# A change to a kernel

A Trainium2 kernel in raw Bass. Each change is traced through the code before it is run; then its result is given, and at the end why.

## The inputs

From the reference program:

~~~python
D_MODEL = 1024
BATCH = 1
SEQ = 256
DEPTH = 2
HEAD_DIM = 64
N_HEAD_SLOTS = D_MODEL // HEAD_DIM
MIX_WIDTH = N_HEAD_SLOTS * HEAD_DIM
HEADS_PER_MIXER = N_HEAD_SLOTS // 2
KV_HEADS = 2
GROUP = HEADS_PER_MIXER // KV_HEADS
HQ = HEADS_PER_MIXER * HEAD_DIM
KVW = KV_HEADS * HEAD_DIM
Q_BLOCK = 128
NSA_CMP_LEN = 32
NSA_CMP_STRIDE = 16
NSA_SEL_LEN = 64
NSA_SEL_TOP = 8
NSA_WINDOW = 512
NSA_FORCE = 1e4
SWA_WINDOW = 128
MOBA_BLOCK = 256
MOBA_TOP = 3
MOBA_Q_CHUNK = 32
REL_BUCKETS = 32
REL_MAX_DIST = 128
D_FF = ((8 * D_MODEL // 3 + 255) // 256) * 256
RMS_EPS = 1e-6
NEG = -1e30
AB_WIDTH = HQ + 6 * KVW + 3 * HEADS_PER_MIXER + HQ + 2 * KVW
CD_WIDTH = HQ + 2 * KVW + 3 * HQ
N_EVEN = (DEPTH + 1) // 2
N_ODD = DEPTH // 2
DEPTH_2 = 1
MIX_WIDTH_2 = D_MODEL
ATTN_WIDTH = MIX_WIDTH_2 // 2
N_Q_HEADS = ATTN_WIDTH // HEAD_DIM
N_KV_HEADS = 2
KV_WIDTH = N_KV_HEADS * HEAD_DIM
TOK_WIDTH = MIX_WIDTH_2 - ATTN_WIDTH
N_TOK_HEADS = TOK_WIDTH // HEAD_DIM
CHUNK = 128
def setup_inputs(seed=0):
    out = dict(first_inputs(seed))
    for name, value in second_inputs(seed + 1).items():
        if name != "x":
            out[name + "_2"] = value
    return out
def setup_inputs(seed=0):
    import zlib
    import numpy as np
    out = dict(_drawn_inputs(seed))
    spreads = {}
    factors = {'swa_sinks': 8.0,
     'b_ada_2': 5.744,
     'g_norm1_2': 5.083,
     'g_q_2': 8.0,
     'g_k_2': 8.0,
     'g_tok_v_2': 8.0,
     'b_s_2': 8.0,
     'g_attn_out_2': 7.397,
     'g_tok_out_2': 7.247,
     'g_norm2_2': 5.274,
     'b_conv_2': 8.0}
    for name, (base, spread) in spreads.items():
        noise = np.random.default_rng([zlib.crc32(name.encode()), seed]).standard_normal(out[name].shape)
        drawn = base * np.exp(spread * noise) if base else spread * noise
        out[name] = __import__('jax').numpy.asarray(drawn.astype(out[name].dtype))
    for name, factor in factors.items():
        out[name] = (out[name] * factor).astype(out[name].dtype)
    return out
~~~

## The kernel

This version passes the check below. Parts that the changes do not touch are left out, as marked.

~~~python
import math
from contextlib import ExitStack
import numpy as np
import concourse.bass as bass
from concourse import mybir
F32 = mybir.dt.float32
F32R = mybir.dt.float32r
ALU = mybir.AluOpType
ACT = mybir.ActivationFunctionType
AX = mybir.AxisListType.X
P = 128
D = 1024
# ... lines 13 to 18 left out
FF = 2816
FT = FF // P
# ... lines 21 to 24 left out
UW = 1024
COPIES = 16
RING = 6
MW = 3 * D
HW = S + 2
AB_UNITS, CD_UNITS, SB_UNITS = 24, 26, 22
FFN_UNITS = 3 * FT
BASE = {}
_p = 0
for _name, _n in (("ab", AB_UNITS), ("f0", FFN_UNITS), ("cd", CD_UNITS), ("f1", FFN_UNITS),
                  ("sb", SB_UNITS), ("f2", FFN_UNITS)):
    BASE[_name] = _p
    _p += _n
N_UNITS = _p
CONST = {}
# ... lines 40 to 47 left out
PARAM = {}
_c = 0
for _name, _n in (("c", KT), ("modb", 6 * 24), ("normw", 11 * KT), ("relblock", 32),
                  ("sinks", H), ("wga", KT * 24), ("pe", CLEN), ("gout", 8), ("gqk", 2),
                  ("gtokv", HD), ("conv", FT * 8), ("bs", 4 * P)):
# ... lines 53 to 76 left out
def shape_constants():
    c = np.zeros((P, CONST_COLS), np.float32)
    def put(name, a):
        at, n = CONST[name]
        a = np.asarray(a, np.float32).reshape(a.shape[0], -1)
        assert a.shape[1] == n, name
        c[:a.shape[0], at:at + n] = a
# ... lines 84 to 127 left out
class Count:
# ... lines 129 to 136 left out
    def enter(self, i, per):
        self.i, self.per, self.first = i, per, self.n
    def leave(self, turns):
        assert self.n - self.first == self.per, (self.n - self.first, self.per)
        self.n = self.first + turns * self.per
        self.i = None
def build_program(nc, A):
    with ExitStack() as ctx:
# ... lines 145 to 151 left out
        raw = sb("raw", [P, RING, UW])
        wH = sb("wH", [P, RING, UW], F32R)
        wL = sb("wL", [P, RING, UW], F32R)
# ... lines 155 to 198 left out
        def const(name, rows=P):
            at, n = CONST[name]
            return con[0:rows, at:at + n]
        def param(name, rows=P):
            at, n = PARAM[name]
            return par[0:rows, at:at + n]
# ... lines 205 to 220 left out
        raw_full = [sem(f"raw_full{i}") for i in range(RING)]
# ... lines 222 to 333 left out
        NUNITS = {"cd": CD_UNITS, "sb": SB_UNITS}
# ... lines 335 to 388 left out
        def gu_banks(phase, t):
            return (bank[t] if phase == "f0" and t < 2 else bank[4 + t % 2]), bank[7 - t % 2]
# ... lines 391 to 410 left out
        TILE0 = {"f0": 0, "f1": FT, "f2": 2 * FT}
# ... lines 412 to 419 left out
        proj_flat = proj[:, :, :].rearrange("p a b -> p (a b)")
        start_slots = [raw[:, 4, :], raw[:, 5, :], modbuf[:, 0, :], modbuf[:, 1, :], modbuf[:, 2, :], modbuf[:, 3, :],
                       vt[:, :, :, :].rearrange("p q a b -> p (q a b)")[:, 0:D], proj_flat[:, 0:D], proj_flat[:, D:2 * D],
                       strips_flat[:, D:2 * D], strips_flat[:, 2 * D:3 * D], strips_flat[:, 3 * D:4 * D],
                       sn[:, :, :].rearrange("p a b -> p (a b)"), pr[:, :, :].rearrange("p a b -> p (a b)"),
                       modbuf[:, 0, :], modbuf[:, 2, :]]
        ON_VECTOR = [n for n in range(2 * KT) if n not in ON_TENSOR]
        def job_value(d):
            if d < JOBS_END["ab"]:
                return 16 * ((d - JOBS_END["start"]) // 2 + 1)
            return 16 * ((d - JOBS_END["ab"]) // 4 + 1)
        def job_buffer(d):
            if d < JOBS_END["start"]:
                q = ON_VECTOR[d]
                return start_slots[q], start_full[q], 16
            if d < JOBS_END["ab"]:
                n = (d - JOBS_END["start"]) % 2
                return modbuf[:, n, :], mod_full[n], job_value(d)
            n = (d - JOBS_END["ab"]) % 4
            return modbuf[:, n, :], job_full[n], job_value(d)
        def cls(p):
            return p % 3, p // 3 + 1
        def wait_unit(eng, p):
            c, n = cls(p)
            eng.wait_ge(unit_used[c], n)
        Y_UNIT = {"cd": BASE["cd"] + 18, "sb": BASE["sb"] + 14}
        FIDX = {"ab": 0, "f0": 1, "f1": 2, "f2": 3}
        def wait_y(eng, phase, b):
            if phase in Y_UNIT:
                wait_unit(eng, Y_UNIT[phase] + (2 * b + 1 if phase == "cd" else 4 + b))
            elif b < 3:
# ... lines 451 to 456 stand in the diff
            return pr[:, b - 2, :] if n > 0 and b >= 2 else sq[:, b % 2, :]
        def wait_mods(eng, m, *parts):
            eng.wait_ge(mod_used, max(JOBS_DONE[m, part] for part in parts))
        block = ctx.enter_context(nc.Block())
        @block.sync
        def _(sp):
            def load_unit(p):
                if p >= N_UNITS:
                    return
                c, n = cls(p)
                slot = p % RING
                if p >= RING:
                    sp.wait_ge(lo_ready[c], n - 2)
                sp.dma_start(raw[:, slot, :], A["weights"][p]).then_inc(raw_full[slot], 16)
            def load_job(d):
                if d >= JOBS_END["ab"] + 4:
                    sp.wait_ge(mod_used, d - 3)
                elif d >= JOBS_END["start"] + 2:
                    sp.wait_ge(mod_used, d - 1)
                dst, landed, _ = job_buffer(d)
                sp.dma_start(dst, A["mods"][d + len(ON_TENSOR)]).then_inc(landed, 16)
            def load_start_job(q):
                if q >= 14:
                    sp.wait_ge(mod_used, ON_VECTOR.index((2, 4)[q - 14]) + 1)
                sp.dma_start(start_slots[q], A["mods"][q]).then_inc(start_full[q], 16)
            class Cursor:
                job = JOBS_END["start"]
            def jobs_upto(n):
                while Cursor.job < n:
                    load_job(Cursor.job)
                    Cursor.job += 1
# ... lines 488 to 496 left out
            load_unit(0)
            load_start_job(2)
            load_start_job(3)
            load_unit(1)
# ... lines 501 to 503 left out
            load_start_job(6)
            load_start_job(7)
            load_unit(2)
            for q in (8, 9, 10, 11, 12, 13, 15, 14):
                load_start_job(q)
            load_unit(3)
            sp.dma_start(hot_cmp, A["hot_cmp"]).then_inc(hot_landed, 16)
            for p in range(4, RING):
                load_unit(p)
            sp.dma_start(par[:, PARAM_FIRST:], A["params"][:, PARAM_FIRST:]).then_inc(par_landed, 16)
            for p in range(6, 8):
                load_unit(p)
            sp.wait_ge(h_ready, KT)
            for g in range(G):
                sp.dma_start(cw[g * HD:(g + 1) * HD], A["cmp_w"][0]).then_inc(cw_landed, 16)
            for p in range(8, 12):
                load_unit(p)
            jobs_upto(JOBS_END["start"] + 2)
            sp.wait_ge(misc_psum, misc["bc"] + 1)
            for n in range(2):
                for g in range(G):
                    sp.dma_start(cw_values[n][g * HD:(g + 1) * HD],
                                 A["cmp_w"][1][:, n * CLEN // 2:(n + 1) * CLEN // 2]).then_inc(cw_landed, 16)
            for p in range(12, 14):
                load_unit(p)
            for s in range(AB_STEPS):
                if s == 6:
                    sp.dma_start(con[:, CONST_FIRST:], A["consts"][:, CONST_FIRST:]).then_inc(con_landed, 16)
                for e in AB_FILL[s]:
                    load_unit(e + RING)
                jobs_upto(ab_jobs(s))
            def ffn(phase):
# ... lines 536 to 561 stand in the diff
                sp.wait_ge(out_ready, b + 1)
                sp.dma_start(A["out"][:, 2 * b:2 * b + 2, :], tt[:, 2 * b:2 * b + 2, :]).then_inc(out_stored, 16)
            sp.wait_ge(out_stored, 64)
        @block.gpsimd
        def _(pool):
            nc.gpsimd.memset(kc[:, :, :], 0.0).then_inc(kc_zero, 1)
            nc.gpsimd.memset(epst[:, :], EPS).then_inc(eps_ready, 1)
            pool.wait_ge(table_out, 16)
            pool.wait_ge(h_ready, KT)
            for a in (0, 4, 1, 5, 2, 6, 3, 7):
                diag = bass.AP(A["table"].tensor, 2 * (P - 1 - a),
                               [[8 * 1024 - 2 * 8, COPIES], [1024, 8], [1, 2 * S]])
                pool.dma_start(strips[a:P:8].rearrange("p a s j -> p a (s j)"), diag).then_inc(strips_landed, 16)
        @block.scalar
        def _(act):
            chain = Count(act_done)
            def link(ins):
                chain.inc(ins)
                act.wait_ge(chain.sem, chain.now())
            class Cursor:
                at = 0
            hi = Cursor()
            def split_high(p, i=None):
                c, n = cls(p)
                slot = p % RING
                if i is None:
                    act.wait_ge(raw_full[slot], 16 * (p // RING + 1))
                    if p >= RING:
                        act.wait_ge(unit_used[c], n - 2)
                else:
                    act.wait_ge(raw_full[slot], i * 16 + 16 * (p // RING + 1))
                    act.wait_ge(unit_used[c], i * 2 + (n - 2))
                nc.scalar.activation(wH[:, slot, :], raw[:, slot, :], ACT.Copy).then_inc(hi_ready[c], 1)
            def split_upto(n):
                while hi.at < min(n, N_UNITS):
                    split_high(hi.at)
                    hi.at += 1
# ... lines 599 to 633 left out
            def raw_a(a, base):
# ... lines 635 to 641 left out
                split_upto(base + RING)
# ... lines 643 to 646 left out
                norm_rstd(n)
            def take_proj(phase, e, dst, scale=1.0, func=ACT.Copy):
                wait_unit(act, BASE[phase] + e)
                nc.scalar.activation(dst, proj_bank(phase, e)[:, 0:S], func, scale=scale).then_inc(proj_done, 1)
            def unit_column(phase, e, scale=1.0):
                wait_unit(act, BASE[phase] + e)
                nc.scalar.activation(ucol[:, e % 2:e % 2 + 1], proj_bank(phase, e)[:, S:S + 1], ACT.Copy,
                                     scale=scale).then_inc(ucol_ready, 1)
                split_upto(BASE[phase] + min(e + 6, NUNITS[phase] + 5 if phase == "cd" else 16))
                act.wait_ge(ucol_ready, SCALED0[phase] + e + 1)
                act.wait_ge(unit_scaled, SCALED0[phase] + e + 1)
            def finish_unit(phase, e, dst, func=ACT.Identity):
                nc.scalar.activation(dst, dst, func, bias=ucol[:, e % 2:e % 2 + 1]).then_inc(proj_done, 1)
            def exp_rows(a, buf, src_banks=None):
                act.wait_ge(neg_ready, a + 1)
                if src_banks is None:
                    cuts = ((0, P), (P, 3 * P))
                else:
                    cuts = ((0, S), (S, 2 * S))
                for q, (lo, up) in enumerate(cuts):
                    src = sn[:, buf, lo:up] if src_banks is None else src_banks[:, lo:up]
                    last = nc.scalar.activation(pr[:, buf, lo:up], src, ACT.Exp, bias=nm[:, a, q:q + 1],
                                                scale=-1.0, accum_out=sm[:, a, q:q + 1])
                last.then_inc(prob_ready, 1)
            def oT_high(o0, n=4):
                for b in range(n):
                    act.wait_ge(oT_psum, o0 + b + 1)
                    nc.scalar.activation(hH[:, 2 * b:2 * b + 2, 0:S], bank[4 + b][:, :].rearrange("p (k s) -> p k s", k=2),
                                         ACT.Copy).then_inc(oTH_ready, 1)
            def ffn(phase, norm, a):
                base = BASE[phase]
                g0 = TILE0[phase]
# ... lines 679 to 686 stand in the diff
                    last.then_inc(col_ready, 1)
                    act.wait_ge(col_ready, at(g0 + t + 1, 2))
                    if phase != "f2":
                        act.wait_ge(g_scaled, at(g0 + t + 1, 2))
                        nc.scalar.activation(sn[:, t % 2, 0:S], sn[:, t % 2, 0:S], ACT.Silu,
                                             bias=fcol[:, t % 2, 0:1]).then_inc(silu_ready, 1)
                        split_high(nxt, i)
                    else:
                        row = conv[:, t] if i is None else conv[:, bass.ds(i * 2 + t, 1)].rearrange("p o c -> p (o c)")
                        act.wait_ge(gu_scaled, at(g0 + t + 1, 2))
                        for n in range(2):
                            z = sq[:, t % 2, n * S:(n + 1) * S]
                            last = nc.scalar.activation(z, z, ACT.Identity, bias=fcol[:, t % 2, n:n + 1])
                        last.then_inc(z_ready, 1)
                        act.wait_ge(z_ready, at(t + 1, 2))
                        for n in range(2):
                            last = nc.scalar.activation(pr[:, t % 2, n * S:(n + 1) * S], sq[:, t % 2, n * S:(n + 1) * S],
# ... lines 704 to 723 stand in the diff
                with act.Fori(0, 7) as i:
                    step(2, i)
# ... lines 726 to 735 stand in the diff
                nc.scalar.preload_act_table_set("natural_log_exp_and_others")
                if norm is not None:
                    norm_b(norm, phase)
            nc.scalar.preload_act_table_set("natural_log_exp_and_others")
            act.wait_ge(par_landed, 16)
            act.wait_ge(eps_ready, 1)
            norm_a(0)
            first_high(0)
            split_upto(2)
            first_high(1)
            nc.scalar.activation(gwH[:, :, :].rearrange("p k n -> p (k n)"), param("wga"),
                                 ACT.Copy).then_inc(gw_ready, 1)
            first_high(2)
            split_upto(3)
            first_high(3)
            act.wait_ge(misc_psum, misc["table"] + 1)
            for n in range(2):
                nc.scalar.activation(pt[:, n, :], bank[n][:, :], ACT.Copy).then_inc(misc_taken if n else table_half, 1)
            act.wait_ge(table_half, 1)
            act.wait_ge(misc_taken, misc["table"] + 1)
            act.dma_start(A["table"], pt[:, :, :].rearrange("p a b -> p (a b)")).then_inc(table_out, 16)
            for k in range(4, KT):
                first_high(k)
            def ab_exp(b):
                src, dst = ab_neg_tile(b), ab_prob_tile(b)
                act.wait_ge(neg_ready, b + 1)
                if b >= 4:
                    act.wait_ge(pt_psum, b - 3)
                for q, (lo, up) in enumerate(((0, P), (P, 3 * P))):
                    last = nc.scalar.activation(dst[:, lo:up], src[:, lo:up], ACT.Exp, bias=nm[:, b, q:q + 1],
                                                scale=-1.0, accum_out=sm[:, b, q:q + 1])
# ... lines 767 to 838 left out
            raw_a(1, BASE["f0"])
            ffn("f0", 1, 2)
            raw_a(2, BASE["cd"])
            base = BASE["cd"]
            end = base + CD_UNITS
# ... lines 844 to 868 left out
            raw_a(3, BASE["f1"])
            ffn("f1", 3, 4)
            raw_a(4, BASE["sb"])
            base = BASE["sb"]
            end = base + SB_UNITS
# ... lines 874 to 978 left out
            split_upto(end + RING)
# ... lines 980 to 983 left out
        def _(dve):
# ... lines 985 to 988 left out
            class Cursor:
                at = 0
                job = 0
            lo = Cursor()
            V = nc.vector
            def split_low(p, i=None):
                c, n = cls(p)
                slot = p % RING
                dve.wait_ge(hi_ready[c], n if i is None else i * 2 + n)
                V.tensor_tensor(wL[:, slot, :], raw[:, slot, :], wH[:, slot, :].bitcast(F32),
                                ALU.subtract).then_inc(lo_ready[c], 1)
            def split_upto(n):
                while lo.at < min(n, N_UNITS):
                    split_low(lo.at)
                    lo.at += 1
            def do_job(d):
# ... lines 1005 to 1015 left out
                elif part == GATE and m < 4:
# ... lines 1017 to 1020 left out
            def jobs_upto(n):
                while lo.job < n:
                    do_job(lo.job)
                    lo.job += 1
# ... lines 1025 to 1049 left out
            def norm_b(i, m, a, base):
# ... lines 1051 to 1073 left out
                split_upto(base + RING)
# ... lines 1075 to 1098 left out
            def neg_scores(a, which, first=3e38):
# ... lines 1100 to 1103 left out
                V.tensor_tensor_reduce(sn[:, slot_of(a), 0:P], bk[:, 0:P], strip(which, slice(P, S)), 1.0, first,
                                       ALU.add, ALU.min, nm[:, a, 0:1])
                V.tensor_tensor_reduce(sn[:, slot_of(a), P:3 * P], bk[:, P:3 * P], strip(which), 1.0, first,
# ... lines 1107 to 1109 left out
                if a >= 2:
                    dve.wait_ge(pv_done, slot_freed(a))
                V.tensor_copy(pt[:, slot_of(a), 0:width], bank[6 + slot_of(a)][:, 0:width]).then_inc(pt_ready, 1)
            def row_factor(a0, gate):
                if a0 == 24:
                    sums = sm[:, a0:a0 + H, :].rearrange("p (i b) q -> p b i q", b=2)
                    link(V.reciprocal(rg[:, 4:8, :], sums[:, 0]))
                    link(V.reciprocal(rg[:, 0:4, :], sums[:, 1]))
                else:
                    link(V.reciprocal(rg[:, :, :], sm[:, a0:a0 + H, :]))
                if gate is not None:
                    gates = gt[:, :, :].rearrange("p q (h j) -> p j h q", j=3)[:, gate]
                    link(V.tensor_tensor(rg[:, :, :], rg[:, :, :], gates, ALU.mult))
            def take_o(j, a0, col, signal=None):
                dve.wait_ge(pv_done, a0 + H)
                for q in range(QT):
                    dst = otok[:, q, col:col + 512].rearrange("p (h d) -> p h d", d=HD)
                    src = bank[2 * (j % 2) + q][:, :].rearrange("p (h d) -> p h d", d=HD)
                    ins = V.tensor_tensor(dst, src, bcast(rg[:, :, q:q + 1], [P, H, HD]), ALU.mult)
                    if q == QT - 1 and signal is not None:
                        ins.then_inc(signal, 1)
                    else:
                        link(ins)
            def oT_low(o0):
                for b in range(4):
                    dve.wait_ge(oTH_ready, o0 + b + 1)
                    V.tensor_tensor(hL[:, 2 * b:2 * b + 2, 0:S], bank[4 + b][:, :].rearrange("p (k s) -> p k s", k=2),
                                    hH[:, 2 * b:2 * b + 2, 0:S].bitcast(F32), ALU.subtract).then_inc(oT_ready, 1)
            def ffn(phase, m):
                base = BASE[phase]
                g0 = TILE0[phase]
                def job(n, t):
# ... lines 1142 to 1148 stand in the diff
                    gate_bank, up_bank = gu_banks(phase, t)
                    if phase != "f2":
                        V.tensor_tensor(sn[:, t % 2, 0:S], gate_bank[:, 0:S], rstd[:, :], ALU.mult).then_inc(g_scaled, 1)
                        V.tensor_tensor(pr[:, t % 2, 0:S], up_bank[:, 0:S], rstd[:, :], ALU.mult).then_inc(gu_scaled, 1)
                        job(0, t)
                        dve.wait_ge(gu_scaled, g0 + t + 1)
                        dve.wait_ge(silu_ready, g0 + t + 1)
                        V.scalar_tensor_tensor(out=sn[:, t % 2, S:2 * S], in0=pr[:, t % 2, 0:S],
                                               scalar=fcol[:, t % 2, 1:2], in1=sn[:, t % 2, 0:S],
                                               op0=ALU.add, op1=ALU.mult).then_inc(af_ready, 1)
                        split_low(nxt)
# ... lines 1160 to 1167 stand in the diff
                            z = sq[:, t % 2, n * S:(n + 1) * S]
                            dst = pr[:, t % 2, n * S:(n + 1) * S]
                            chain.inc(V.scalar_tensor_tensor(out=dst[:, 1:S], in0=z[:, 0:S - 1],
                                                             scalar=row[:, 4 * n:4 * n + 1], in1=dst[:, 1:S],
                                                             op0=ALU.mult, op1=ALU.add))
                        dve.wait_ge(chain.sem, chain.now())
                        for n in range(2):
                            z = sq[:, t % 2, n * S:(n + 1) * S]
                            dst = pr[:, t % 2, n * S:(n + 1) * S]
                            ins = V.scalar_tensor_tensor(out=dst[:, 0:S - 1], in0=z[:, 1:S],
                                                         scalar=row[:, 4 * n + 2:4 * n + 3], in1=dst[:, 0:S - 1],
                                                         op0=ALU.mult, op1=ALU.add)
                        ins.then_inc(conv_ready, 1)
                        if nxt < N_UNITS:
                            split_low(nxt)
                        dve.wait_ge(conv_ready, t + 1)
# ... lines 1184 to 1190 stand in the diff
                                    ALU.subtract).then_inc(aL_ready, 1)
                    if phase != "f2":
# ... lines 1193 to 1206 stand in the diff
            V.scalar_tensor_tensor(out=sc1[:, 0:4, :], in0=modb[:, 0:4, KT:2 * KT], scalar=1.0, in1=nw[:, :, 0],
                                   op0=ALU.add, op1=ALU.mult)
            V.scalar_tensor_tensor(out=sc1[:, 4:6, :], in0=modb[:, 4:6, KT:2 * KT], scalar=1.0, in1=normw[:, 8:10, :],
                                   op0=ALU.add, op1=ALU.mult)
            V.tensor_tensor(gw1[:, 0:4, :], modb[:, 0:4, 2 * KT:24], nw[:, :, 1], ALU.mult)
            V.tensor_copy(gw1[:, 4:6, :], modb[:, 4:6, 2 * KT:24])
            link(V.tensor_copy(mv[:, :, :], modb[:, :, 0:KT]))
            def first_rows(k):
                dve.wait_ge(mod_used, ON_VECTOR.index(2 * k) + 1)
                V.scalar_tensor_tensor(out=tt[:, k, :], in0=x[:, k, :], scalar=sc1[:, 0, k:k + 1],
                                       in1=rstd[:, :], op0=ALU.mult, op1=ALU.mult).then_inc(hf_ready, 1)
            def first_low(k):
                dve.wait_ge(hH_ready, k + 1)
                V.scalar_tensor_tensor(out=hL[:, k, 0:S], in0=tt[:, k, :], scalar=mv[:, 0, k:k + 1],
                                       in1=hH[:, k, 0:S].bitcast(F32), op0=ALU.add, op1=ALU.subtract
                                       ).then_inc(h_ready, 1)
            jobs_upto(2)
            dve.wait_ge(rstd_ready, 1)
            first_rows(0)
            split_upto(1)
            first_low(0)
            jobs_upto(3)
            first_rows(1)
            split_upto(2)
            jobs_upto(4)
            first_low(1)
            jobs_upto(5)
            first_rows(2)
            jobs_upto(6)
            dve.wait_ge(gw_ready, 1)
            V.tensor_tensor(gwL[:, :, :].rearrange("p k n -> p (k n)"), param("wga"),
                            gwH[:, :, :].rearrange("p k n -> p (k n)").bitcast(F32), ALU.subtract).then_inc(gw_ready, 1)
# ... lines 1239 to 1271 left out
            def ab_neg(b):
                h, dst = ab_head(b), ab_neg_tile(b)
                which, first = (h, 3e38) if b < 16 else (8 + h, nsink[:, h:h + 1])
# ... lines 1275 to 1278 left out
                V.tensor_tensor_reduce(dst[:, 0:P], bk[:, 0:P], strip(which, slice(P, S)), 1.0, first,
                                       ALU.add, ALU.min, nm[:, b, 0:1])
                V.tensor_tensor_reduce(dst[:, P:3 * P], bk[:, P:3 * P], strip(which), 1.0, first,
# ... lines 1282 to 1368 left out
            norm_b(0, 0, 1, BASE["f0"])
            ffn("f0", 1)
            norm_b(1, 1, 2, BASE["cd"])
            base = BASE["cd"]
            end = base + CD_UNITS
# ... lines 1374 to 1423 left out
            for e in range(18, CD_UNITS):
# ... lines 1425 to 1427 left out
            norm_b(2, 2, 3, BASE["f1"])
            ffn("f1", 3)
            norm_b(3, 3, 4, BASE["sb"])
            base = BASE["sb"]
            end = base + SB_UNITS
# ... lines 1433 to 1583 left out
        def _(pe):
            mm = nc.tensor.matmul
            def unit_ready(p, i=None):
                c, n = cls(p)
# ... lines 1588 to 1611 left out
            def project(phase, e):
                p = BASE[phase] + e
# ... lines 1614 to 1616 left out
                slot = p % RING
# ... lines 1618 to 1623 left out
            def first_units(p0, outs, a):
# ... lines 1625 to 1627 left out
                for k in range(KT):
                    pe.wait_ge(h_ready, KT * a + k + 1)
                    cols = slice(k * P, (k + 1) * P)
                    for e, out in outs.items():
                        slot = (p0 + e) % RING
# ... lines 1633 to 1650 left out
            def y_unit(phase, m, p):
                unit_ready(p)
                slot = p % RING
# ... lines 1654 to 1662 left out
            def token_out(i, p):
                unit_ready(p)
                pe.wait_ge(oT_ready, OT0 + i // 2 + 1)
                slot = p % RING
# ... lines 1667 to 1671 left out
            def attention_out(b, p):
                unit_ready(p)
                slot = p % RING
# ... lines 1675 to 1688 left out
                    last = nc.tensor.transpose(bank[6 + slot_of(a)][:, n * P:(n + 1) * P], pr[:, slot_of(a), n * P:(n + 1) * P],
                                               ident)
                last.then_inc(pt_psum, 1)
            def pv(a, h, j, vcol):
                pe.wait_ge(pt_ready, a + 1)
                g = h // 4
                v = [vt[:, kt, vcol, g * HD:(g + 1) * HD] for kt in range(QT)]
                o = [bank[2 * (j % 2) + q][:, h * HD:(h + 1) * HD] for q in range(QT)]
                w = pt[:, slot_of(a), :]
                mm(o[0], w[:, 0:P], v[0], start=True, stop=True, skip_group_check=True)
                mm(o[1], w[:, P:2 * P], v[0], start=True, stop=False, skip_group_check=True)
                mm(o[1], w[:, 2 * P:3 * P], v[1], start=False, stop=True, skip_group_check=True).then_inc(pv_done, 1)
            def turn_otok(phase_n):
                pe.wait_ge(otok_ready, phase_n)
                for b in range(4):
                    for n in range(2):
                        for q in range(QT):
                            f = 2 * b + n
                            last = nc.tensor.transpose(bank[4 + b][:, n * S + q * P:n * S + (q + 1) * P],
                                                       otok[:, q, f * P:(f + 1) * P], ident)
                    last.then_inc(oT_psum, 1)
            def keep_clock(bk, n):
                for _ in range(n):
                    mm(bk[:, 384:512], ident, ones, start=True, stop=True, skip_group_check=True)
            def ffn(phase, a):
                base = BASE[phase]
                g0 = TILE0[phase]
                def gate_up(t, i=None):
                    def at(n, per):
                        return n if i is None else i * per + n
                    if t >= 2:
                        pe.wait_ge(gu_scaled, at(g0 + t - 1, 2))
# ... lines 1721 to 1727 stand in the diff
                        slot = p % RING
                        H3 = wH[:, slot, :].rearrange("p (k n) -> p k n", k=KT)
                        L3 = wL[:, slot, :].rearrange("p (k n) -> p k n", k=KT)
                        for k in range(KT):
# ... lines 1732 to 1738 stand in the diff
                    if phase == "f0" and t == 0:
                        pe.wait_ge(gu_scaled, g0 + 2)
                    for m in range(KT):
                        out = bank[m // 2][:, (m % 2) * S:(m % 2 + 1) * S]
                        last = three(out, wH[:, slot, m * P:(m + 1) * P], wL[:, slot, m * P:(m + 1) * P],
                                     aH[:, t % 2, :], aL[:, t % 2, :], t == 0 and m % 2 == 0, t == FT - 1)
                        if t == FT - 1 and m in (1, 3, 5):
                            last.then_inc(y_ready, 1)
# ... lines 1747 to 1753 stand in the diff
                    gate_up(t)
                    down(t - 2)
                with pe.Fori(0, 6) as i:
                    gate_up(4, i)
                    down(2, i)
                    gate_up(5, i)
                    down(3, i)
                for t in range(16, FT):
                    gate_up(t)
                    down(t - 2)
                down(FT - 2)
                down(FT - 1)
            def scores(a, h, qtile, ktile):
                r = slice((h // 4) * HD, (h // 4 + 1) * HD)
                q, k = proj[r, qtile + h % 4, :], proj[r, ktile, :]
                bk = bank[4 + slot_of(a)]
                mm(bk[:, 0:P], q[:, 0:P], k[:, 0:P], start=True, stop=True, skip_group_check=True)
                mm(bk[:, P:3 * P], q[:, P:2 * P], k, start=True, stop=True,
                   skip_group_check=True).then_inc(scores_psum, 1)
            pe.wait_ge(par_landed, 16)
            def shift_product(q):
                k = MODS[q][1]
                pe.wait_ge(start_full[q], 16)
                for n in range(KT):
                    last = mm(bank[7][:, k * HD:(k + 1) * HD], start_slots[q][:, n * P:(n + 1) * P],
                              bcast(cvec[:, n:n + 1], [P, HD]), start=(n == 0), stop=(n == KT - 1),
                              skip_group_check=True)
                last.then_inc(shift_psum, 1)
            def first_products(e, ks):
                if ks[0] == 0:
                    unit_ready(e)
                for k in ks:
# ... lines 1786 to 1840 left out
            def ab_project(e):
# ... lines 1842 to 1845 left out
                slot = e % RING
# ... lines 1847 to 1887 left out
            def ab_turn(b):
# ... lines 1889 to 1892 left out
                elif b >= 2:
# ... lines 1894 to 1898 left out
            def ab_pv(s):
                t, _, _, vcol = ab_heads(s)
                f = t if s < 8 else 4 + t
                first = s >= 8 or s % 2 == 0
# ... lines 1903 to 1906 left out
                if first and f >= 2:
                    pe.wait_ge(fT_ready, f - 1 if f < 4 else f)
                cols = [slice(i * HD, (i + 1) * HD) for i in range(2)]
                for i in range(2):
                    mm(o[cols[i], 0:S], vt[:, 0, vcol, cols[i]], pt[:, i, 0:S], start=first, stop=False,
# ... lines 1912 to 1921 left out
            def ab_out(e):
# ... lines 1923 to 1929 left out
                slot = e % RING
# ... lines 1931 to 2016 left out
            base = BASE["cd"]
            for e in range(18):
# ... lines 2019 to 2026 left out
                elif e >= 3:
# ... lines 2028 to 2152 left out
            base = BASE["sb"]
# ... lines 2154 to 2208 left out
def kernel(**inputs):
# ... lines 2210 to 2214 left out
    units = np.zeros((N_UNITS, P, UW), np.float32)
    def columns(at, w, cols):
        for n in range(len(cols) // P):
            sel = w[:, cols[n * P:(n + 1) * P]]
            units[at + n] = sel.reshape(KT, P, P).transpose(1, 0, 2).reshape(P, UW)
        return at + len(cols) // P
    r = np.arange
    w = a["w_in_ab"][0]
    cuts = dict(zip(("qa", "kc", "vc", "ks", "vs", "kw", "vw", "ga", "qb", "kb", "vb"),
                    np.cumsum([0, 512, 128, 128, 128, 128, 128, 128, 24, 512, 128])))
    p = BASE["ab"]
    for name in ("kc", "vc", "ks", "vs", "vw", "vb", "kw"):
        p = columns(p, w, cuts[name] + r(P))
    p = columns(p, w, cuts["qa"] + paired)
    p = columns(p, w, cuts["kb"] + r(P))
    p = columns(p, w, cuts["qb"] + paired)
    rows = a["w_out_ab"][0][np.concatenate([paired, 512 + paired])]
    units[p:p + KT] = rows.reshape(KT, P, D)
    wga = w[:, cuts["ga"]:cuts["ga"] + 24]
    w = a["w_in_cd"][0]
    p = columns(BASE["cd"], w, paired)
    p = columns(p, w, 512 + r(P))
    p = columns(p, w, 768 + r(1024))
    p = columns(p, w, 640 + r(P))
    p = columns(p, w, 1792 + r(512))
    columns(p, a["w_out_cd"][0], r(D))
    w = a["w_in_2"][0]
    p = columns(BASE["sb"], w, 1280 + r(512))
    p = columns(p, w, 768 + r(512))
    p = columns(p, w, 512 + r(P))
    p = columns(p, w, paired[0:P])
    p = columns(p, w, 640 + r(P))
    p = columns(p, w, paired[P:])
    w = a["w_out_2"][0]
    units[p:p + 4] = w[512:].reshape(4, P, D)
    for b in range(4):
        units[p + 4 + b] = w[:512, 256 * b:256 * (b + 1)].reshape(4, P, 256).transpose(1, 0, 2).reshape(P, UW)
# ... lines 2252 to 2260 stand in the diff
    def put(name, v, rows=P, at=0):
        c0 = PARAM[name][0] + at
        params[:rows, c0:c0 + v.shape[1]] = v
    put("c", tiles(a["c"][0]))
    for m in range(4):
        put("modb", tiles(a["mod_b"][m // 2, m % 2]), at=24 * m)
    put("modb", tiles(a["b_ada_2"][0]), at=96)
    put("normw", tiles(a["norm_w"].reshape(-1)))
    put("normw", tiles(a["g_norm1_2"][0]), at=64)
    put("normw", tiles(a["g_norm2_2"][0]), at=72)
    put("normw", tiles(a["g_final_2"]), at=80)
    put("gout", tiles(a["g_attn_out_2"][0]))
    put("gout", tiles(a["g_tok_out_2"][0]), at=4)
    put("gqk", np.tile(a["g_q_2"][0], 2)[:, None])
    put("gqk", np.tile(a["g_k_2"][0], 2)[:, None], at=1)
    put("gtokv", np.tile(a["g_tok_v_2"], (P, 1)))
    put("sinks", np.tile(a["swa_sinks"], (P, 1)))
    put("pe", np.tile(a["nsa_cmp_pe"][0].T, (2, 1)))
    put("wga", wga.reshape(KT, P, 24).transpose(1, 0, 2).reshape(P, -1))
    cw = np.concatenate([a["w_conv_2"][0], a["b_conv_2"]], 0)
    cw = cw.reshape(4, 2, FT, P).transpose(3, 2, 1, 0)
    put("conv", cw.reshape(P, -1))
    bs = a["b_s_2"][0].reshape(4, 2, P)
    put("bs", np.repeat(bs.transpose(1, 0, 2), HD, 0).reshape(P, -1))
    blk = np.zeros((4, REL, 4, H), np.float32)
    for n in range(4):
        blk[n, :, n, :] = a["rel_table"][:, :H]
    put("relblock", blk.reshape(P, 32))
    matrices = [*a["mod_w"].reshape(4, D, MW), a["w_ada_2"][0][:, 0:MW], a["w_ada_2"][0][:, MW:]]
    mods = np.zeros((len(MODS), P, D), np.float32)
    for n, (m, j) in enumerate(MODS):
        cols = matrices[m][:, j * P:(j + 1) * P]
# ... lines 2293 to 2297 left out
    arrays = {
        "weights": units,
# ... lines 2300 to 2318 left out
~~~

## The check

Each version is built for the chip and then run in the instruction-level simulator with its race detector on. The run must end, and the outputs must be finite and agree with the reference within bounds. A version can fail by a data race, a semaphore race, a deadlock, NaN or inf, wrong values, a read of memory that it has not written, or a refusal by the build. The simulator fills memory that was never written with NaN and refuses most reads of bytes that still belong to an earlier tile. The race detector takes semaphore waits and drains, with what follows from them, as order. Queue order serves between TensorE's matmuls and transposes, except in the row-tile case below; on another engine it does not order a compute instruction's write after an earlier compute instruction's read, whatever the distance. It also counts as data races, when nothing orders them, two engines on one PSUM bank and 32-partition quadrant, reads included; two matmuls from different row tiles of one tiling mode into one bank and quadrant; and two Pool instructions in which different Q7 cores both read or both write the same 16 partitions, the cores being counted from each operand's start partition. A wait on an engine's compute instruction covers its earlier compute instructions. Most reads of SBUF or PSUM bytes last written under another tensor's name are refused, padding included.

## Change 1, to the kernel above

~~~diff
--- before.py
+++ after.py
@@ -451,6 +451,12 @@
                 eng.wait_ge(y_ready, 3 * FIDX[phase] + b + 1)
             else:
                 wait_unit(eng, 23 if phase == "ab" else BASE[phase] + 3 * FT - 1)
+        def gate_unit(base, t):
+            return base + (2 * t if t < 2 else 3 * t - 2)
+        def down_unit(base, t):
+            return base + (3 * t + 6 if t < FT - 2 else 2 * FT + t)
+        def next_units(base, t):
+            return base + (2 * t + 6 if t < 2 else 3 * t + 4)
         def bcast(ap, shape):
             return ap.broadcast_to(shape)
         def squares_buffer(n, b):
@@ -536,26 +542,30 @@
                 base = BASE[phase]
                 d0 = JOBS_END["sb"] if phase == "f2" else JOBS_END[phase] - 5 * KT
                 assert Cursor.job == d0
-                load_unit(base + 6)
-                load_unit(base + 7)
+                for p in range(6, 10):
+                    load_unit(base + p)
                 jobs_upto(Cursor.job + jobs_of(phase, 0))
+                for p in range(10, 12):
+                    load_unit(base + p)
                 for t in range(FT):
-                    load_unit(base + 3 * t + 9)
-                    load_unit(base + 3 * t + 10)
+                    p = next_units(base, t) + RING
+                    load_unit(p)
+                    load_unit(p + 1)
                     if t + 1 < FT:
                         jobs_upto(Cursor.job + jobs_of(phase, t + 1))
-                    load_unit(base + 3 * t + 8)
+                    if t >= 2:
+                        load_unit(p + 2)
                     if phase == "f0" and t == 8:
                         sp.dma_start(crow[:, 1, :], bass.AP(A["c"].tensor, D, [[0, P], [1, D]])).then_inc(c_landed, 16)
             ffn("f0")
-            for e in range(2, CD_UNITS):
+            for e in range(4, CD_UNITS):
                 load_unit(BASE["cd"] + e + RING)
                 jobs_upto(cd_jobs(e))
             ffn("f1")
-            for e in range(2, SB_UNITS):
+            for e in range(4, SB_UNITS):
                 load_unit(BASE["sb"] + e + RING)
                 jobs_upto(JOBS_END["f1"] + min(KT, 2 * e // 3))
-                if e == 2:
+                if e == 4:
                     sp.dma_start(wst, A["w_s"]).then_inc(wst_landed, 16)
             ffn("f2")
             for b in range(4):
@@ -679,8 +689,8 @@
                 def step(t, i=None):
                     def at(n, per):
                         return n if i is None else i * per + n
-                    nxt = base + 3 * t + 6
-                    up_class, up_count = cls(base + 3 * t + 1)
+                    nxt = next_units(base, t)
+                    up_class, up_count = cls(gate_unit(base, t) + 1)
                     act.wait_ge(unit_used[up_class], at(up_count, 2))
                     for n, bk in enumerate(gu_banks(phase, t)):
                         last = nc.scalar.activation(fcol[:, t % 2, n:n + 1], bk[:, S:S + 1], ACT.Copy)
@@ -704,20 +714,20 @@
                                                         ACT.Identity, bias=row[:, 4 * n + 3:4 * n + 4],
                                                         scale=row[:, 4 * n + 1:4 * n + 2])
                         last.then_inc(zc_ready, 1)
-                        if nxt < N_UNITS:
-                            split_high(nxt, i)
-                            split_high(nxt + 1, i)
+                        for p in (nxt, nxt + 1):
+                            if p < N_UNITS:
+                                split_high(p, i)
                         act.wait_ge(conv_ready, at(t + 1, 2))
                         nc.scalar.activation(sn[:, t % 2, 0:S], pr[:, t % 2, 0:S], ACT.Silu).then_inc(silu_ready, 1)
                     act.wait_ge(af_ready, at(g0 + t + 1, 2))
                     if t >= 2:
-                        down_class, down_count = cls(base + 3 * (t - 2) + 2)
+                        down_class, down_count = cls(down_unit(base, t - 2))
                         act.wait_ge(unit_used[down_class], at(down_count, 2))
                     nc.scalar.activation(aH[:, t % 2, :], sn[:, t % 2, S:2 * S], ACT.Copy).then_inc(aH_ready, 1)
                     if phase != "f2":
                         split_high(nxt + 1, i)
-                    if t >= 2:
-                        split_high(base + 3 * t + 2, i)
+                    if t >= 2 and nxt + 2 < N_UNITS:
+                        split_high(nxt + 2, i)
                 assert hi.at == base + RING
                 step(0)
                 step(1)
@@ -726,10 +736,10 @@
                     step(3, i)
                 for t in range(16, FT):
                     step(t)
-                hi.at = base + 3 * FT + 5
+                hi.at = base + 3 * FT + 4
                 if phase != "f2":
                     shift_high(a)
-                    split_high(base + 3 * FT + 2)
+                    split_upto(base + 3 * FT + 5)
                 if phase == "f0":
                     act.wait_ge(c_landed, 32)
                     nc.scalar.activation(crow[:, 1, :], crow[:, 1, :], ACT.Silu).then_inc(csil_ready, 1)
@@ -1142,7 +1152,7 @@
                     if n < jobs_of(phase, t):
                         jobs_upto(lo.job + 1)
                 def step(t):
-                    nxt = base + 3 * t + 6
+                    nxt = next_units(base, t)
                     dve.wait_ge(col_ready, g0 + t + 1)
                     if t == 0:
                         dve.wait_ge(rstd_ready, NORMS.index(f"A{m}") + 1)
@@ -1160,8 +1170,8 @@
                     else:
                         V.tensor_tensor(sq[:, t % 2, 0:S], gate_bank[:, 0:S], rstd[:, :], ALU.mult)
                         V.tensor_tensor(sq[:, t % 2, S:2 * S], up_bank[:, 0:S], rstd[:, :], ALU.mult).then_inc(gu_scaled, 1)
-                        if t >= 2:
-                            split_low(base + 3 * t - 1)
+                        if t >= 3 and nxt - 1 < N_UNITS:
+                            split_low(nxt - 1)
                         row = conv[:, t]
                         dve.wait_ge(zc_ready, t + 1)
                         for n in range(2):
@@ -1184,7 +1194,7 @@
                         dve.wait_ge(silu_ready, g0 + t + 1)
                         V.tensor_tensor(sn[:, t % 2, S:2 * S], sn[:, t % 2, 0:S], pr[:, t % 2, S:2 * S],
                                         ALU.mult).then_inc(af_ready, 1)
-                        if nxt < N_UNITS:
+                        if nxt + 1 < N_UNITS:
                             split_low(nxt + 1)
                     dve.wait_ge(aH_ready, g0 + t + 1)
                     V.tensor_tensor(aL[:, t % 2, :], sn[:, t % 2, S:2 * S], aH[:, t % 2, :].bitcast(F32),
@@ -1193,14 +1203,12 @@
                         split_low(nxt + 1)
                         job(1, t)
                         if t >= 2:
-                            split_low(base + 3 * t + 2)
-                    elif t == FT - 1:
-                        split_low(base + 3 * t + 2)
+                            split_low(nxt + 2)
                 for t in range(FT):
                     step(t)
-                lo.at = base + 3 * FT + 5
+                lo.at = base + 3 * FT + 4
                 if phase != "f2":
-                    split_low(base + 3 * FT + 2)
+                    split_upto(base + 3 * FT + 5)
             dve.wait_ge(par_landed, 16)
             link(V.tensor_scalar(nsink[:, :], param("sinks"), -1.0, None, ALU.mult))
             nw = normw[:, 0:8, :].rearrange("p (m n) k -> p m n k", n=2)
@@ -1721,7 +1729,7 @@
                     for n, bk in enumerate(gu_banks(phase, t)):
                         if (t, n) == (1, 0) and phase != "f2":
                             continue
-                        p = base + 3 * t + n
+                        p = gate_unit(base, t) + n
                         unit_ready(p, i)
                         if t == 1 and n == 1:
                             pe.wait_ge(rstd_ready, NORMS.index(f"A{a}") + 1)
@@ -1732,7 +1740,7 @@
                             last = three(bk[:, 0:HW], H3[:, k], L3[:, k], hH[:, k], hL[:, k], k == 0, k == KT - 1)
                         last.then_inc(unit_used[p % 3], 1)
                 def down(t, i=None):
-                    p = base + 3 * t + 2
+                    p = down_unit(base, t)
                     unit_ready(p, i)
                     pe.wait_ge(aL_ready, g0 + t + 1 if i is None else i * 2 + (g0 + t + 1))
                     slot = p % RING
@@ -1747,7 +1755,7 @@
                     last.then_inc(unit_used[p % 3], 1)
                 first = dict(enumerate(gu_banks(phase, 0)))
                 if phase != "f2":
-                    first[3] = gu_banks(phase, 1)[0]
+                    first[2] = gu_banks(phase, 1)[0]
                 first_units(base, first, a)
                 gate_up(1)
                 for t in range(2, 4):
@@ -2252,9 +2260,10 @@
     for name, wi, wo in (("f0", a["ffn_w_in"][0], a["ffn_w_out"][0]), ("f1", a["ffn_w_in"][1], a["ffn_w_out"][1]),
                          ("f2", a["w_up_2"][0], a["w_down_2"][0])):
         for t in range(FT):
-            columns(BASE[name] + 3 * t, wi, t * P + r(P))
-            columns(BASE[name] + 3 * t + 1, wi, FF + t * P + r(P))
-            units[BASE[name] + 3 * t + 2] = wo[t * P:(t + 1) * P]
+            at = BASE[name] + (2 * t if t < 2 else 3 * t - 2)
+            columns(at, wi, t * P + r(P))
+            columns(at + 1, wi, FF + t * P + r(P))
+            units[BASE[name] + (3 * t + 6 if t < FT - 2 else 2 * FT + t)] = wo[t * P:(t + 1) * P]
     def tiles(v):
         return v.reshape(-1, P).T
     params = np.zeros((P, PARAM_COLS), np.float32)
~~~

### Trace

1. Hunks in order.
 - Helpers: `gate_unit`, `down_unit`, `next_units`, index arithmetic only.
 - SP `ffn`: prologue loads 6..11, loop loads `next_units + RING`; the cd and sb loops start at 4, and `wst` goes at e == 4. Touches `raw`, `raw_full`, `lo_ready`.
 - ACT `step`: `nxt`, `up_class`, `down_class` and the third split change, as do `hi.at` and the tail. Touches `wH`, `hi_ready`, `unit_used`.
 - DVE `step`: the same for `wL`, `lo_ready`, `lo.at`.
 - PE: `gate_up`, `down` and the key in `first` (3 becomes 2).
 - Host: the packing order of `units`.

2. Is the numbering a bijection onto 0..65? FT = 22. Gates and ups: t=0 gives 0,1; t=1 gives 2,3; t=2 gives 4,5; t=3 gives 7,8; t=4 gives 10,11; t=21 gives 61,62. Downs: 0 gives 6, 1 gives 9, 2 gives 12, 19 gives 63, then 20 gives 44+20=64 and 21 gives 65. Every number occurs once. The host lines use the same two formulas, and `columns(at, ...)`, `columns(at + 1, ...)` match `gate_unit + n`. Packing and consumption agree.

3. Does PE consume in numeric order? `cls(p)` counts uses per class, so each class must rise in order. PE issues units 0,1,2 (`first[2]`), then `gate_up(1)`, which skips n = 0 and uses 3. Next come gate 2 (4,5), down 0 (6), gate 3 (7,8), down 1 (9). The loop runs gate 4 (10,11), down 2 (12), gate 5 (13,14), down 3 (15). It advances t by 2 and units by 6 over 6 trips, to t=15. Then t=16..21 with downs 14..19 ends at 61,62,63, followed by 64 and 65. For f2, `first` holds 0,1 and `gate_up(1)` does 2,3. The order is strictly increasing. Six units per trip means 2 per class and 1 per slot, which matches `i * 2` in the printed `split_high` and `at(..., 2)`. The inside of `unit_ready` and the end of `first_units` are left out; the printed part of the latter takes its slot from `p0 + e`.

4. Do the ACT splits respect slot reuse? `next_units(t)` is `gate_unit(t) + 6`: 6, 8, 10, 13, ..., 67. The third is `nxt + 2 = 3t + 6`, which is `down_unit(t-2) + 6`. `split_high(p)` waits `unit_used[c] >= n - 2`, the count of unit p-6. Step 2 splits 10, 11, 12 over units 4, 5, 6. Step 15 (trip 6, t=3) splits 49, 50, 51 over 43, 44, 45. Step 21 splits 67, 68, 69 over 61, 62, 63. `raw_full` grows by 16 per slot per six units, as `i * 16` says.
 The wait for `gate_unit + 1` at the step head is on the later of the two matmul groups, so the gate bank is covered too, since a wait covers TensorE's earlier instructions. Before `aH` is overwritten, `down_unit(base, t - 2)` is waited for, and it is the reader of `aH[:, t % 2]`. The write of wH is ordered after its readers.

5. Do the DVE splits come in the same class order? For f0 and f1: `nxt`, `nxt + 1`, and from t=2 `nxt + 2`, giving 6,7,8,9,10,11,12,... to 69. For f2: step 0 does 6,7; step 1 does 8,9; step 2 does 10,11; step 3 does `nxt - 1` = 12, then 13,14. Step 20 does 63, 64, 65, the last allowed by `nxt + 1 < N_UNITS` (269 < 270). Step 21 has nxt-1 = 66, equal to N_UNITS relative to the base, and skips. ACT in f2 splits the same set: step 19 ends with 63, step 20 does 64,65, and 66 is refused. Nothing is split twice or left out.

6. Phase tails. Steps 20 and 21 split 66..69; `hi.at` and `lo.at` become base+70 and `split_upto(base + 71)` does unit 70, whose slot held 64 (down 20). `raw_a` and `norm_b` then call `split_upto` to 72 and take 71, over 65 (down 21). `assert hi.at == base + RING` still holds for the next ffn. The cursors agree.

7. SP loads. Units up to base+5 come from the phase before: the cd loop ends at 25+6 = 31, which is f1's 5, and the sb loop at 21+6 = 27, which is f2's 5. The list `AB_FILL` is left out. Then 6..11; t=0 loads 12,13; t=1 14,15; t=2 16,17,18; t=21 73,74,75. The cd and sb loops resume at 4+6 = 10, which is base+76. No gap and no repeat. Each load waits `lo_ready[c] >= n - 2`, the low split of p-6; that split itself waited for the high one, so both readers of `raw` are done. No DMA overtakes a reader.

8. Can the loads and jobs deadlock? Loads 6..9 wait for low splits of 0..3 and loads 10, 11 for 4, 5; `norm_b` does those by `split_upto(base + RING)`, before ffn's own jobs. In the loop, loads `p`, `p + 1` of trip t wait for `nxt`, `nxt + 1` in DVE step t. Those come before `job(1, t)`, whose jobs were loaded in trip t-1. Jobs of t+1 are issued next; `job(0, t+1)` comes a step later. In f0 and f1, `load_unit(p + 2)` waits for step t's last split. There is no cycle.
 Raw arrives in time: step 2 needs 12 (after low 6, step 0), step 3 needs 13 (after low 7) and 14, 15 (after low 8, 9, step 1). In f2, load 18 waits for low 12 in step 3, and ACT first needs it at the end of step 4.

9. PE against the splitters. `gate_up(t)` needs 3t-2 and 3t-1, split in step t-2, and `down(t-2)` needs 3t, also step t-2. That step needs gate t-2 and down t-4, both issued earlier. In f2 unit 3t is low-split in DVE step t-1, after `gu_scaled`, and that needs `gate_up(t-1)`, issued earlier; `hi` for it was done at the end of ACT step t-2. For f0, `down(0)` still waits `gu_scaled >= g0 + 2`, which needs only gates 0 and 1. The wait chain always points backwards.

10. Moved small transfers. `wst` is sent after sb's load 10, which waits for low 70 at the end of f1's ffn; this delays it and weakens no order. cd jobs now start at e=4, after the same low 70; at e=5 the load waits for 71 in `norm_b`. The job targets at later e are unchanged, so `assert Cursor.job == d0` keeps its value. `wait_y` uses BASE+65, which is still down 21.

11. PSUM: the key change moves only the weight; the output remains `gu_banks(phase, 1)[0]`, bank 1 in f0 and 5 in f1. ACT's reads for t=0 are in other banks (0 and 7, or 4 and 7). Banks stay apart, as the Trainium skill demands of engines running side by side.

12. No fault was found. The riskiest access is the third split into the slot a down unit just left (unit 3t+6 over 3t); `act.wait_ge(unit_used[c], i * 2 + (n - 2))` closes it. What remains uncertain is left-out code in `first_units` and `norm_b`. The forecast is a pass.

Verdict before the run: it passes the check (chance of passing: 91 in 100).

### Result

The version deadlocked.

~~~text
DeadlockException: Deadlock detected!
simulate(): machine quiescent with 13 timeline(s) still parked — deadlock:
  The program has branches, so an instruction said to be still to come may never run.
  Core 0: PE is stuck at I-10972 (EventSemaphore, just before kernel.py:1598): lo_ready2 (Sem117) is 89 and must be >= 90. Everything found on this core that adds to it has run; DVE I-5077 (TensorTensor, kernel.py:1008) is the last in program order.
  Core 0: SP is stuck at I-878 (DMACopy, kernel.py:573): out_ready (Sem241) is 0 and must be >= 1. DVE I-5120 (TensorScalarPtr, kernel.py:1052) would add 1, but comes 16 instructions after I-5096, where DVE is stuck;
~~~

## Trying a fix

PE waits for `lo_ready2` >= 90; 89 increments exist and all have run. `BASE["f2"]` is 204, and only unit 269, down 21, is the 90th of class 2. SP and DVE merely wait behind it. So one low split of class 2 is never issued. In f2 the old line `split_low(base + 3 * t - 1)` under `t >= 2` split unit 5 at t=2, then 8, 11 and so on. The left-out code before f2 therefore likely ends at unit 4 on DVE. The new guard `t >= 3` starts at 12, and steps 0 to 2 split 6 to 11, so unit 5 (209, class 2) is lost; trace step 5 took it as done. The repair must split it before unit 8 and before `gate_up(2)`. At t=0 `nxt - 1` is 5, so admitting that step suffices. Elsewhere the printed split sequences have no gap.

~~~diff
--- before.py
+++ after.py
@@ -1171,5 +1171,5 @@
                         V.tensor_tensor(sq[:, t % 2, 0:S], gate_bank[:, 0:S], rstd[:, :], ALU.mult)
                         V.tensor_tensor(sq[:, t % 2, S:2 * S], up_bank[:, 0:S], rstd[:, :], ALU.mult).then_inc(gu_scaled, 1)
-                        if t >= 3 and nxt - 1 < N_UNITS:
+                        if t not in (1, 2) and nxt - 1 < N_UNITS:
                             split_low(nxt - 1)
                         row = conv[:, t]
~~~

DVE's f2 order becomes 5, 6, 7 up to 65, and class 2 reaches 90. ACT's `assert hi.at == base + RING` puts the high split of 5 before its step 0, whose `col_ready` DVE has already awaited, so no cycle arises. Steps 1 and 2 stay excluded, since 7 and 9 are already split. The risk is the inferred left-out entry to f2, or a race the deadlock hid; the count of exactly one missing makes a pass likely. Chance of passing: 90 in 100.

The patched version passed the check.

The run bears out that the low split of unit 5 was the missing increment; no second fault showed. The patched version was not run on a chip. It cures the fault: the data and the increment are both produced, and no wait is loosened. It gives up no part of the change. The lines by which DVE enters f2 are left out; that they leave unit 5 unsplit was inferred from the removed line, and the count of 89 and the pass agree with it. No other printed place needs the same mend.

## Why change 1 failed

The rule comes from the code: each unit must be split exactly once per engine, in rising order within its class. Before the change, f2's trip t=2 did this for unit 5, ahead of 8. A lost increment shows only at the end where, as here, each later split of the class meets the wait before it. A chip would hang as well. Likely, `gate_up(2)` also multiplied by a stale `wL`; no value comparison was reached.

The trace in hindsight. Step 5 went wrong. It began f2's list at 6 ("step 0 does 6,7") and concluded "Nothing is split twice or left out", assuming that units 0 to 5 were split on entry. Step 8 made the same assumption: "`norm_b` does those by `split_upto(base + RING)`". The printed DVE calls of `norm_b` carry the bases of f0, cd, f1 and sb; none printed carries f2's.

The removed line answered the question, since 8 and 11 are units that the old `nxt`, `nxt + 1` skipped and 5 was f2's own debt. Step 6's "The cursors agree" checked only the ends of f0 and f1; ACT has `assert hi.at == base + RING`, while no such assert is printed for `lo.at` on DVE. The index arithmetic recounted in steps 2 to 4 holds.

Step 9 went wrong too: its "`gate_up(t)` needs 3t-2 and 3t-1, split in step t-2" fails at t=2, whose units 4 and 5 no printed step of the new ffn splits, and for unit 7 at t=3, which step 0 splits. Its "In f2 unit 3t is low-split in DVE step t-1" holds only from t=4 on, since units 6 and 9 are split in steps 0 and 1. Its "The wait chain always points backwards" therefore passed over unit 5, which the patched version splits in step 0.

To carry over. When a change renumbers the work of a loop, list what each removed line did, its first and last trips included, and find the new line that does it or the reason why it is no longer needed, for every engine and phase. A unit that the old first trip picked up shows what the entry state lacked.
